# A change to a kernel

A Trainium2 kernel in Tile for eight cores. Each change is traced through the code before it is run; then its result is given, and at the end why.

## The inputs

From the reference program:

~~~python
D_MODEL = 1024
BATCH = 1
SEQ = 1024
DEPTH = 1
GDN_HEADS = 8
GDN_DK = 128
GDN_DV = 128
GDN_CONV = 4
GDN_CHUNK = 64
MLA_HEADS = 8
MLA_Q_RANK = 384
MLA_KV_RANK = 256
MLA_NOPE = 128
MLA_ROPE = 64
MLA_V = 128
ROPE_THETA = 10000.0
Q_BLOCK = 128
D_FF = 2816
FFN_CONV = 3
EPS = 1e-6
SPLIT_SIZES = (
    3 * GDN_HEADS * GDN_DK if GDN_DK == GDN_DV else 2 * GDN_HEADS * GDN_DK + GDN_HEADS * GDN_DV,
    GDN_HEADS * GDN_DV,
    GDN_HEADS,
    GDN_HEADS,
    MLA_Q_RANK,
    MLA_KV_RANK,
    MLA_ROPE,
    D_MODEL,
    D_MODEL,
)
D_IN = sum(SPLIT_SIZES)
kernel_name = "hybrid_gdn_mla_convffn_block"
_drawn_inputs = setup_float32
def setup_float32(seed: int = 0) -> dict:
    key = jax.random.key(0)
    ks = jax.random.split(key, 24)
    L, D = DEPTH, D_MODEL
    nrm = lambda k, shape, fan: jax.random.normal(k, shape, jnp.float32) * (fan ** -0.5)
    gain = lambda k, n: 1.0 + 0.05 * jax.random.normal(k, (L, n), jnp.float32)
    a_log = jnp.log(jax.random.uniform(ks[3], (L, GDN_HEADS), jnp.float32, 1.0, 16.0))
    dt = jnp.exp(jax.random.uniform(ks[4], (L, GDN_HEADS), jnp.float32, math.log(1e-3), math.log(1e-1)))
    dt_bias = dt + jnp.log(-jnp.expm1(-dt))
    return {
        "x": jax.random.normal(ks[0], (BATCH, SEQ, D), jnp.float32),
        "norm_mix_g": gain(ks[1], D),
        "w_in": nrm(ks[2], (L, D, D_IN), D),
        "conv_qkv_w": nrm(ks[5], (L, GDN_CONV, SPLIT_SIZES[0]), GDN_CONV),
        "gdn_a_log": a_log,
        "gdn_dt_bias": dt_bias,
        "gdn_norm_g": gain(ks[6], GDN_DV),
        "mla_q_norm_g": gain(ks[7], MLA_Q_RANK),
        "w_uq": nrm(ks[8], (L, MLA_Q_RANK, MLA_HEADS * (MLA_NOPE + MLA_ROPE)), MLA_Q_RANK),
        "mla_kv_norm_g": gain(ks[9], MLA_KV_RANK),
        "w_ukv": nrm(ks[10], (L, MLA_KV_RANK, MLA_HEADS * (MLA_NOPE + MLA_V)), MLA_KV_RANK),
        "w_o_gdn": nrm(ks[11], (L, GDN_HEADS * GDN_DV, D), GDN_HEADS * GDN_DV),
        "w_o_mla": nrm(ks[12], (L, MLA_HEADS * MLA_V, D), MLA_HEADS * MLA_V),
        "w_out": nrm(ks[13], (L, D, D), D),
        "norm_ffn_g": gain(ks[14], D),
        "w_up": nrm(ks[15], (L, D, 2 * D_FF), D),
        "conv_ffn_w": nrm(ks[16], (L, FFN_CONV, 2 * D_FF), FFN_CONV),
        "w_down": nrm(ks[17], (L, D_FF, D), D_FF),
        "norm_final_g": 1.0 + 0.05 * jax.random.normal(ks[18], (D,), jnp.float32),
    }
def setup_float32(seed=0):
    import zlib
    import numpy as np
    out = dict(_drawn_inputs(seed))
    spreads = {}
    factors = {'gdn_norm_g': 14.728, 'mla_q_norm_g': 8.0, 'mla_kv_norm_g': 8.0, 'norm_ffn_g': 5.809}
    for name, (base, spread) in spreads.items():
        noise = np.random.default_rng([zlib.crc32(name.encode()), seed]).standard_normal(out[name].shape)
        drawn = base * np.exp(spread * noise) if base else spread * noise
        out[name] = __import__('jax').numpy.asarray(drawn.astype(out[name].dtype))
    for name, factor in factors.items():
        out[name] = (out[name] * factor).astype(out[name].dtype)
    return out
def setup_inputs():
    return {k: jnp.asarray(v).astype(jnp.bfloat16) for k, v in setup_float32(0).items()}
~~~

## The kernel

This version passes the check below. Parts that the changes do not touch are left out, as marked.

~~~python
from contextlib import ExitStack
import numpy as np
import ml_dtypes
from concourse import mybir
import concourse.bass as bass
BF = mybir.dt.bfloat16
F = mybir.dt.float32
H = mybir.dt.float16
A = mybir.AluOpType
ACT = mybir.ActivationFunctionType
AX = mybir.AxisListType
GROUPS = [list(range(8))]
ALL = ("core_a", "core_b", "hbm")
NEG = -1.0e30
def input_shard_spec():
    return {
        "w_uq": (None, None, ALL),
        "w_ukv": (None, None, ALL),
        "gdn_a_log": (None, ALL),
        "gdn_dt_bias": (None, ALL),
    }
def _tables():
    p = np.arange(128)
    J, I = p[:, None], p[None, :]
    ident = (J == I).astype(np.float32)
    mask_u = np.where(J > I, NEG, 0.0)
    mask_q = np.where(J < I, NEG, 0.0)
# ... lines 28 to 42 left out
def kernel(tc, ins, outs):
# ... lines 44 to 51 left out
    SC = float((128 + 64) ** -0.5)
    with tc.sbuf_pool(name="cst", bufs=1) as C, tc.sbuf_pool(name="ring", bufs=6) as WR, \
# ... lines 54 to 57 left out
        E = phase0.enter_context(tc.sbuf_pool(name="early", bufs=1))
        phase = ExitStack()
        PX = phase.enter_context(tc.sbuf_pool(name="phx", bufs=1))
        phase1 = ExitStack()
        P1 = phase1.enter_context(tc.sbuf_pool(name="pha", bufs=1))
        def xs(name, dt=BF):
            return PX.tile([128, 1024], dt, name=name, tag="xs", bufs=9)
        def psa(dt=F):
            return PA.tile([128, 1024], dt, name="psa", tag="psa")
        def psb(dt=F):
            n = 512 if dt == F else 1024
            return PB.tile([128, n], dt, name="psb", tag="psb")
        def bc(ap, n):
            return ap.unsqueeze(2).to_broadcast([ap.shape[0], ap.shape[1], n])
        def bm(ap, n):
            return ap.unsqueeze(1).to_broadcast([ap.shape[0], n, ap.shape[1]])
        def v3(ap, n=128):
            return ap.rearrange("p (a b) -> p a b", b=n)
        def nosync(inst, other):
            tc.add_manual_dep(inst.ins, other.ins.name, mybir.DependencyInfo(
                mybir.DependencyClass.NoSync, mybir.DependencyReason.DATA), reason="issue order")
        def sync_on(inst, other):
            tc.add_manual_dep(inst.ins, other.ins.name, mybir.DependencyInfo(
                mybir.DependencyClass.Sync, mybir.DependencyReason.DATA), reason="after")
        nc.scalar.preload_act_table_set("natural_log_exp_and_others")
        cb = C.tile([128, cb_np.shape[1]], BF, name="cb")
        NR = 8 + 8 + 3 + 2 + 1 + 12
        rowp = C.tile([NR, 128], BF, name="rowp")
        rowf = C.tile([44, 3, 128], BF, name="rowf")
        hd = C.tile([128, 2], BF, name="hd")
        xo = W.tile([128, 1024], BF, name="xo")
        xh = W.tile([2, 1024], BF, name="xh")
        xt = [xs("x%d" % t) for t in range(8)]
        rtab = C.tile([128, 66], F, name="rtab")
        tri = C.tile([128, 128], F, name="tri")
# ... lines 93 to 107 left out
        wct = PX.tile([128, 8, 768], BF, name="wct", tag="wcs", bufs=1)
        wc = wct[:, :, 0:720]
        def sdma(**kw):
            late_dmas.append(nc.sync.dma_start(**kw))
        sdma(out=wc, in_=w_in[:, 4096:4816].rearrange("(k p) c -> p k c", p=128))
# ... lines 113 to 116 left out
        wq = P1.tile([128, 4, 8, 128], BF, name="wq")
# ... lines 118 to 120 left out
        wuq = W.tile([128, 3, 192], BF, name="wuq")
        sdma(out=wuq[:], in_=ins["w_uq"][0].rearrange("(k p) c -> p k c", p=128))
        wukv = W.tile([128, 2, 256], BF, name="wukv")
# ... lines 124 to 126 left out
        def ring(name):
            return WR.tile([128, 4, 1024], BF, name=name, tag="ring")
        def ring2(name, src):
            hs = []
            for i in range(2):
                t_ = ring(name + str(i))
                ringdma[name + str(i)] = nc.sync.dma_start(out=t_[:], in_=src[i * 512:(i + 1) * 512, :].rearrange("(k p) c -> p k c", p=128))
                hs.append(t_)
            return lambda k, c0, c1: hs[k // 4][:, k % 4, c0:c1]
# ... lines 136 to 139 left out
        w_ou = ring2("w_out", ins["w_out"][0])
        ident = cb[:, 0:128]
        identh = C.tile([128, 128], H, name="identh")
        late_dve.append(nc.vector.tensor_copy(identh[:], ident))
        mask_u = cb[:, 128:256]
        mask_q = cb[:, 256:384]
        lev = [cb[:, 384 + l * 128:512 + l * 128] for l in range(7)]
        rope = cb[:, 384 + 896:384 + 896 + 1024]
        onesb = C.tile([128, 128], BF, name="onesb")
        nc.gpsimd.memset(onesb[:], 1.0)
        onesn = C.tile([128, 128], BF, name="onesn")
        nc.gpsimd.memset(onesn[:], 1.0 / 128)
        onesf = C.tile([128, 128], F, name="onesf")
        nc.gpsimd.memset(onesf[:], 1.0)
        cst = C.tile([128, 4], F, name="cst")
# ... lines 155 to 158 left out
        def newton(out, in_, scale, eps):
            sh = list(in_.shape)
            v = SM.tile(sh, F, name="nv", tag="nv%d" % sh[-1])
            y = SM.tile(sh, F, name="ny", tag="ny%d" % sh[-1])
            t = SM.tile(sh, F, name="nt", tag="nt%d" % sh[-1])
            nc.vector.tensor_scalar(v[:], in_, scale, eps, A.mult, A.add)
            nc.vector.tensor_scalar(y[:].bitcast(mybir.dt.int32), v[:].bitcast(mybir.dt.int32), -0.5, 1597463007.0, A.mult, A.add)
            for i in range(2):
                nc.vector.scalar_tensor_tensor(t[:], y[:], -0.5, y[:], A.mult, A.mult)
                nc.vector.tensor_tensor(t[:], t[:], v[:], A.mult)
                last = nc.vector.scalar_tensor_tensor(out if i == 1 else y[:], t[:], 1.5, y[:], A.add, A.mult)
            return last
        pcol_ps = psb(BF)
        nc.tensor.transpose(pcol_ps[:, 0:NR], rowp[:], ident[0:NR, 0:NR])
        pcol = C.tile([128, NR], F, name="pcol")
        late_dve.append(nc.vector.tensor_copy(pcol[:], pcol_ps[:, 0:NR]))
        g_mix, g_ffn, g_q, g_kv = pcol[:, 0:8], pcol[:, 8:16], pcol[:, 16:19], pcol[:, 19:21]
        g_gdn = pcol[:, 21:22]
        ssx = C.tile([128, 4], F, name="ssx")
        nc.gpsimd.memset(ssx[:], 1.0)
        rx2 = C.tile([128, 2], F, name="rx2")
        rx1 = C.tile([128, 1], F, name="rx1")
        rx = C.tile([128, 8, 1], F, name="rx")
        junk = E.tile([128, 8, 128], F, name="junk0", tag="trig", bufs=1)[:].rearrange("p a b -> p (a b)")
        nc.scalar.activation(junk[:, 0:512], xo[:, 0:512], ACT.Square, accum_out=ssx[:, 0:1])
        nc.vector.scalar_tensor_tensor(junk[:, 512:1024], xo[:, 512:1024], 1.0, xo[:, 512:1024], A.mult, A.mult, accum_out=ssx[:, 1:2])
        nc.vector.tensor_tensor(ssx[:, 0:1], ssx[:, 0:1], ssx[:, 1:2], A.add)
        rx1_i = newton(rx1[:], ssx[:, 0:1], 1.0 / 1024, 1e-6)
        for d_ in late_dmas:
            sync_on(d_, rx1_i)
        for d_ in late_dve:
            nosync(d_, rx1_i)
        with tc.collective(replica_groups=GROUPS, shared_outs=[rx[:]], sems=1) as cc:
            inc = cc.remote_dma_broadcast_einops(rx[:], rx1[:], remote_sem=cc.sems[0], repeat="R p f -> S p R f")
            cc.wait_inc(cc.sems[0], inc, acquire=[rx[:]])
        nc.scalar.activation(junk[0:2, :], xh[:], ACT.Square, accum_out=ssx[0:2, 2:3])
        newton(rx2[0:2, 0:1], ssx[0:2, 2:3], 1.0 / 1024, 1e-6)
        dgx = P1.tile([128, 9, 128], H, name="dgx")
        dgh = P1.tile([2, 2], H, name="dgh")
        nc.vector.tensor_scalar(dgx[:, 8], ident, rx1[:, 0:1], None, A.mult)
        nc.vector.tensor_scalar(dgh[:], ident[0:2, 0:2], rx2[0:2, 0:1], None, A.mult)
        hT = P1.tile([128, 8, 1026], H, name="hT")
        nc.gpsimd.memset(hT[:, :, 0:2], 0.0)
        hTo = W.tile([128, 8, 130], H, name="hTo")
        for m0 in (0, 3, 6):
            nm_ = min(3, 8 - m0)
            ps = psb()
            for m in range(nm_):
                k = m0 + m
                nc.tensor.matmul(ps[:, m * 130:m * 130 + 2], xh[:, k * 128:(k + 1) * 128], dgh[:], start=True, stop=True)
                nc.tensor.matmul(ps[:, m * 130 + 2:(m + 1) * 130], xo[:, k * 128:(k + 1) * 128], dgx[:, 8], start=True, stop=True)
            nc.vector.tensor_tensor(hTo[:, m0:m0 + nm_], v3(ps[:, 0:nm_ * 130], 130), bc(g_mix[:, m0:m0 + nm_], 130), A.mult)
        diag = P1.tile([128, 12, 128], BF, name="diag")
        for c in range(3):
            for j in range(4):
                nc.gpsimd.tensor_scalar(diag[:, 4 * c + j], ident, pcol[:, 22 + 4 * c + j:23 + 4 * c + j], None, A.mult)
        for t in range(8):
            dgi = nc.vector.tensor_scalar(dgx[:, t], ident, rx[:, t], None, A.mult)
        for g in range(2):
            for k in range(8):
                ps = psb()
                for q in range(4):
                    nc.tensor.matmul(ps[:, q * 128:(q + 1) * 128], xt[4 * g + q][:, k * 128:(k + 1) * 128], dgx[:, 4 * g + q], start=True, stop=True)
                dst = hT[:, k, 2 + g * 512:2 + (g + 1) * 512]
                if k % 2 == 0 or k == 7:
                    nc.scalar.activation(dst, ps[:, 0:512], ACT.Copy, scale=g_mix[:, k:k + 1])
                else:
                    nc.vector.tensor_scalar(dst, ps[:, 0:512], g_mix[:, k:k + 1], None, A.mult)
        pab = psb()
        for n in range(8):
            for k in range(8):
                nc.tensor.matmul(pab[:, n * 16:(n + 1) * 16], hT[:, k, 2 + n * 128:130 + n * 128], wc[:, k, 0:16], start=k == 0, stop=k == 7)
        ab = C.tile([128, 8, 16], F, name="ab")
        nc.vector.tensor_copy(ab[:], v3(pab[:, 0:128], 16))
        abh = C.tile([128, 2, 8], F, name="abh")
        nc.vector.tensor_copy(abh[:, 0].unsqueeze(2), ab[:, :, bass.ds(pid, 1)])
        nc.vector.tensor_copy(abh[:, 1].unsqueeze(2), ab[:, :, bass.ds(pid + 8, 1)])
        pqk = psa()
        pq, pkv = pqk[:, 0:384], pqk[:, 512:832]
        for k in range(8):
            nc.tensor.matmul(pq[:, 0:384], hTo[:, k, 2:130], wc[:, k, 16:400], start=k == 0, stop=k == 7)
        for k in range(8):
            nc.tensor.matmul(pkv[:, 0:320], hTo[:, k, 2:130], wc[:, k, 400:720], start=k == 0, stop=k == 7)
        ssc = C.tile([128, 2], F, name="ssc")
        rc = C.tile([128, 2], F, name="rc")
        jc = xs("junk")
        nc.scalar.activation(jc[:, 0:384], pq[:, 0:384], ACT.Square, scale=float(384.0 ** -0.5), accum_out=ssc[:, 0:1])
        nc.scalar.activation(jc[:, 384:640], pkv[:, 0:256], ACT.Square, scale=1.0 / 16, accum_out=ssc[:, 1:2])
        newton(rc[:], ssc[:], 1.0, 1e-6)
        cn = xs("cn", H)
        nc.vector.tensor_scalar(cn[:, 0:384], pq[:, 0:384], rc[:, 0:1], None, A.mult)
        nc.vector.tensor_scalar(cn[:, 384:640], pkv[:, 0:256], rc[:, 1:2], None, A.mult)
        kp = C.tile([128, 4, 32], F, name="kp")
# ... lines 252 to 261 left out
        for j in range(6):
            nc.tensor.transpose(pt[:, j * 128:(j + 1) * 128], cn[:, j * 128:(j + 1) * 128], identh)
        cmy = W.tile([128, 768], H, name="cmy")
        nc.vector.tensor_tensor(v3(cmy[:, 0:640]), v3(pt[:, 0:640]), bc(pcol[:, 16:21], 128), A.mult)
        nc.vector.tensor_copy(cmy[:, 640:768], pt[:, 640:768])
        cT = W.tile([128, 8, 768], H, name="cT")
        with tc.collective(replica_groups=GROUPS, shared_outs=[cT[:]], sems=1) as cc:
            inc = cc.remote_dma_broadcast_einops(cT[:], cmy[:], remote_sem=cc.sems[0], repeat="R p f -> S p R f")
            cc.wait_inc(cc.sems[0], inc, acquire=[cT[:]], expected_ns=6000)
        probe = C.tile([128, 1], H, name="probe")
        probe_i = nc.gpsimd.tensor_copy(probe[:], cT[:, 0, 0:1])
        for wn in ("w_o_gdn", "w_o_mla", "w_out"):
            for i in range(2):
                sync_on(ringdma[wn + str(i)], probe_i)
        hdf = C.tile([128, 2], F, name="hdf")
        nosync(nc.vector.tensor_copy(hdf[:], hd[:]), dgi)
        ea = C.tile([128, 1], F, name="ea")
        ea_i = nc.scalar.activation(ea[:], hdf[:, 0:1], ACT.Exp)
        xa = C.tile([128, 4, 8], F, name="xa")
# ... lines 281 to 287 left out
        glog = C.tile([128, 8], F, name="glog")
        nc.vector.tensor_scalar(glog[:], xa[:, 3], ea[:], -1.0, A.mult, A.mult)
        trig = E.tile([128, 8, 128], F, name="trig", tag="trig", bufs=1)
# ... lines 291 to 293 left out
        gcol = C.tile([128, 8], F, name="gcol")
        nc.vector.tensor_copy(gcol[:], pgc[:, 0:8])
        ngc = C.tile([128, 8], F, name="ngc")
# ... lines 297 to 300 left out
        egr = E.tile([128, 1024], BF, name="egr")
# ... lines 302 to 304 left out
        gl = C.tile([128, 8], F, name="gl")
        nc.vector.tensor_copy(gl[:].unsqueeze(2), v3(pG[:])[:, :, 127:128])
        dT = E.tile([128, 1024], BF, name="dT")
        for n in range(8):
            nc.scalar.activation(dT[:, n * 128:(n + 1) * 128], pG[:, n * 128:(n + 1) * 128], ACT.Exp, bias=ngc[:, n:n + 1])
        egl = C.tile([128, 8], F, name="egl")
        nc.scalar.activation(egl[:], gl[:], ACT.Exp)
        ecol = C.tile([128, 8], F, name="ecol")
        nc.scalar.activation(ecol[:], gcol[:], ACT.Exp)
        dcol = C.tile([128, 8], F, name="dcol")
# ... lines 315 to 317 left out
        beta = C.tile([128, 8], F, name="beta")
        def project(c, nm):
            zp = P1.tile([128, 1028], BF, name="zp" + nm, tag="zp", bufs=3)
# ... lines 321 to 334 left out
            th = P1.tile([128, 1024], BF, name="th", tag="th", bufs=1)
# ... lines 336 to 338 left out
            s2 = W.tile([128, 1040], BF, name="act_" + nm, tag="wa", bufs=4)[:, 0:1024]
# ... lines 340 to 356 left out
        rk = C.tile([128, 8], F, name="rk")
# ... lines 358 to 360 left out
        rkb = C.tile([128, 3, 8], F, name="rkb")
# ... lines 362 to 376 left out
        U = xs("U")
        for g in range(2):
# ... lines 379 to 382 left out
            nc.vector.tensor_tensor(U[:, gs], ps[:], drk[:, gs], A.mult)
        def Uo_(l):
            uo = xs("Uo")
            (nc.vector if l < 2 else nc.gpsimd).tensor_tensor(v3(uo[:]), v3(U[:]), bm(lev[l], 8), A.mult)
            return uo
        Uo = [Uo_(0), Uo_(1)]
        T = [None, None]
        TT = [None, None]
        for g in range(2):
# ... lines 392 to 394 left out
            T[g] = PX.tile([128, 512], BF, name="T", tag="T", bufs=4)
            nc.vector.tensor_tensor(v3(T[g][:]), bm(ident, 4), v3(ps[:]), A.subtract)
            TT[g] = PX.tile([128, 512], BF, name="TT", tag="TT", bufs=4)
            nc.vector.tensor_tensor(v3(TT[g][:]), bm(ident, 4), v3(Uo[0][:, g * 512:(g + 1) * 512]), A.subtract)
        for l in range(1, 7):
            if l < 6:
                Uo.append(Uo_(l + 1))
            for g in range(2):
# ... lines 403 to 407 left out
                X = PX.tile([128, 512], BF, name="X", tag="X", bufs=3)
                nc.scalar.activation(X[:], ps[:], ACT.Copy, scale=-1.0)
                if l < 6:
# ... lines 411 to 415 left out
                    Tn = PX.tile([128, 512], BF, name="T", tag="T", bufs=4)
# ... lines 417 to 422 left out
                TTn = PX.tile([128, 512], BF, name="TT", tag="TT", bufs=4)
# ... lines 424 to 428 left out
        gg = W.tile([128, 1040], H, name="gg", tag="wa", bufs=4)[:, 0:1024]
        hg = C.tile([128, 1], F, name="hg")
        nc.vector.tensor_scalar(hg[:], g_gdn, 0.5, None, A.mult)
        ps = psa()
# ... lines 433 to 435 left out
        for g in range(2):
            gs = slice(g * 512, (g + 1) * 512)
            th = P1.tile([128, 512], H, name="thg", tag="thg", bufs=1)
# ... lines 439 to 442 left out
        phase1.close()
        S2 = phase1.enter_context(tc.sbuf_pool(name="phb", bufs=1, reuse_waits="tile"))
        rht = PX.tile([128, 8, 768], BF, name="rht", tag="wcs", bufs=1)
        vbk, kda, dq = rht[:, :, 0:256], rht[:, :, 256:512], rht[:, :, 512:768]
# ... lines 447 to 454 left out
        hb = C.tile([128, 8], F, name="hb")
# ... lines 456 to 468 left out
        qs = C.tile([128, 8], F, name="qs")
        nc.vector.tensor_copy(qs[:], pqs[:, 0:8])
        uw = S2.tile([128, 8, 256], BF, name="uw")
        PMT = S2.tile([128, 8, 256], BF, name="PMT")
# ... lines 473 to 492 left out
        S = [None]
        for n in range(7):
# ... lines 495 to 498 left out
            sn = S2.tile([128, 128], BF, name="S", tag="S", bufs=8)
            nc.vector.tensor_copy(sn[:], ps[:, 0:128])
            S.append(sn)
        so_a = W.tile([128, 8, 130], H, name="so_a")
        so_b = W.tile([128, 8, 130], H, name="so_b")
        for so in (so_a, so_b):
            nc.gpsimd.memset(so[:, 0, 0:2], 0.0)
        cfw = C.tile([128, 3, 44], F, name="cfw")
        for j in range(3):
            pf = psb(BF)
            nc.tensor.transpose(pf[:, 0:44], rowf[:, j], ident[0:44, 0:44])
            nc.vector.tensor_copy(cfw[:, j, 0:22], pf[:, 0:22])
            nc.vector.tensor_scalar(cfw[:, j, 22:44], pf[:, 22:44], 0.5, None, A.mult)
        sig = {}
        def branch(b):
            sg = W.tile([128, 8, 130], H, name="sig%d" % b)
            for m0 in (0, 6):
                ps = psa()
                nm_ = min(6, 8 - m0)
                for m in range(nm_):
                    o_ = (m // 3) * 512 + (m % 3) * 130
                    for k in range(8):
                        nc.tensor.matmul(ps[:, o_:o_ + 130], w_br[b](k, (m0 + m) * 128, (m0 + m + 1) * 128), hTo[:, k], start=k == 0, stop=k == 7)
                for b_ in range((nm_ + 2) // 3):
                    w_ = min(3, nm_ - 3 * b_)
                    ti = nc.scalar.activation(sg[:, m0 + 3 * b_:m0 + 3 * b_ + w_], v3(ps[:, b_ * 512:b_ * 512 + w_ * 130], 130), ACT.Tanh, scale=0.5)
                    for l_ in lnops:
                        nosync(ti, l_)
            nc.gpsimd.tensor_scalar(sg[:], sg[:], 0.5, 0.5, A.mult, A.add)
            sig[b] = sg
        branch(0)
        wsw = E.tile([128, 3, 128], BF, name="wsw")
# ... lines 531 to 533 left out
        qn = E.tile([128, 1024], H, name="qn")
        qp = E.tile([128, 1024], H, name="qp")
        kn = E.tile([128, 1024], H, name="kn")
        for nm, w_, r0, nj in (("kn", lambda j: wukv[:, j, 0:128], 3, 2), ("qn", lambda j: wuq[:, j, 0:128], 0, 3), ("qp", lambda j: wsw[:, j], 0, 3)):
            ps = psa()
            for g in range(2):
                for j in range(nj):
                    mm = nc.tensor.matmul(v3(ps[:, g * 512:(g + 1) * 512]), w_(j), cT[:, 4 * g:4 * g + 4, (r0 + j) * 128:(r0 + j + 1) * 128], start=j == 0, stop=j == nj - 1)
            if nm == "qp":
                nc.vector.tensor_tensor(qp[:], ps[:], rope, A.mult)
            else:
                nc.scalar.activation((kn if nm == "kn" else qn)[:], ps[:], ACT.Copy)
        vv = E.tile([128, 8, 128], BF, name="vv")
        ps = psa()
        for n in range(8):
            for j in range(2):
                nc.tensor.matmul(ps[:, n * 128:(n + 1) * 128], cT[:, n, (3 + j) * 128:(4 + j) * 128], wukv[:, j, 128:256], start=j == 0, stop=j == 1)
        nc.scalar.activation(vv[:], v3(ps[:]), ACT.Copy)
        wlate = []
        for k in range(8):
            t_ = xs("wlate%d" % k)
            nc.sync.dma_start(out=t_[:], in_=w_in[k * 128:(k + 1) * 128, 4816 + 1024:4816 + 2048])
            wlate.append(t_)
        w_br[1] = lambda k, c0, c1: wlate[k][:, c0:c1]
        mx = C.tile([128, 8, 4], F, name="mx")
        for i in (3, 7, 2, 6, 1, 5, 0, 4):
            nw = (i + 1) * 128
            ps = psa() if i >= 4 else psb()
            isl = slice(i * 128, (i + 1) * 128)
            for c0 in range(0, nw, 512):
                c1 = min(nw, c0 + 512)
                last = c1 == nw
                nc.tensor.matmul(ps[:, c0:c1], qn[:, isl], kn[:, c0:c1], start=True, stop=False)
                nc.tensor.matmul(v3(ps[:, c0:c1]), qp[:, isl], cT[:, c0 // 128:c1 // 128, 640:768], start=False, stop=not last)
            nc.tensor.matmul(ps[:, isl], ident, mask_q, start=False, stop=True)
            nc.vector.tensor_reduce(mx[:, i, 0:1], ps[:, 0:nw], AX.X, A.max)
            nc.vector.tensor_scalar(mx[:, i, 1:2], mx[:, i, 0:1], -SC, None, A.mult)
            pi = S2.tile([128, 1024], BF, name="pi", tag="pi", bufs=3)
            nc.scalar.activation(pi[:, 0:nw], ps[:, 0:nw], ACT.Exp, scale=SC, bias=mx[:, i, 1:2], accum_out=mx[:, i, 2:3])
            nc.vector.reciprocal(mx[:, i, 3:4], mx[:, i, 2:3])
            dgr = S2.tile([128, 128], H, name="dgr", tag="dgr", bufs=3)
            nc.vector.tensor_scalar(dgr[:], ident, mx[:, i, 3:4], None, A.mult)
            pT = S2.tile([128, 1024], BF, name="pT", tag="pT", bufs=3)
            for c0 in range(0, nw, 512):
                c1 = min(nw, c0 + 512)
                pp = psb()
                for j in range(c0 // 128, c1 // 128):
                    nc.tensor.matmul(pp[:, j * 128 - c0:(j + 1) * 128 - c0], pi[:, j * 128:(j + 1) * 128], dgr[:], start=True, stop=True)
                if c0 == 0:
                    nc.scalar.activation(pT[:, c0:c1], pp[:, 0:c1 - c0], ACT.Copy)
                else:
                    nc.vector.tensor_copy(pT[:, c0:c1], pp[:, 0:c1 - c0])
            pob = psb()
            for j in range(i + 1):
                nc.tensor.matmul(pob[:, 0:128], vv[:, j], pT[:, j * 128:(j + 1) * 128], start=j == 0, stop=j == i)
            nc.scalar.activation(so_b[:, i, 2:130], pob[:, 0:128], ACT.Copy)
        sob_i = nc.vector.tensor_copy(so_b[:, 1:8, 0:2], so_b[:, 0:7, 128:130])
        so_s = C.tile([128, 8], F, name="so_s")
        og = S2.tile([128, 1024], BF, name="og")
        osq = S2.tile([128, 512], BF, name="osq")
        for g in range(2):
            po = psb()
            for n in range(4 * g, 4 * g + 4):
                sl = slice((n % 4) * 128, (n % 4 + 1) * 128)
                if n > 0:
                    nc.tensor.matmul(po[:, sl], PMT[:, n, 128:256], S[n][:], start=True, stop=False)
                nc.tensor.matmul(po[:, sl], kda[:, n, 128:256], uw[:, n, 0:128], start=n == 0, stop=True)
            for n in range(4 * g, 4 * g + 4):
                sl = slice((n % 4) * 128, (n % 4 + 1) * 128)
                nc.scalar.activation(osq[:, sl], po[:, sl], ACT.Square, accum_out=so_s[:, n:n + 1])
            nc.vector.tensor_tensor(og[:, g * 512:(g + 1) * 512], po[:], gg[:, g * 512:(g + 1) * 512], A.mult)
        nc.vector.tensor_tensor(so_s[:], so_s[:], qs[:], A.add)
        ro = C.tile([128, 8], F, name="ro")
        newton(ro[:], so_s[:], 1.0 / 128, 5.12e-10)
        on_ = S2.tile([128, 1024], H, name="on_")
        pot = psb(H)
        for n in range(8):
            nc.vector.tensor_scalar(on_[:, n * 128:(n + 1) * 128], og[:, n * 128:(n + 1) * 128], ro[:, n:n + 1], None, A.mult)
            nc.tensor.transpose(pot[:, n * 128:(n + 1) * 128], on_[:, n * 128:(n + 1) * 128], identh)
        nc.vector.tensor_scalar(so_a[:, :, 2:130], v3(pot[:]), hg[:], None, A.mult)
        nc.vector.tensor_copy(so_a[:, 1:8, 0:2], so_a[:, 0:7, 128:130])
        branch(1)
        rec = []
        waits = []
        for so, nm in ((so_a, "ao_a"), (so_b, "ao_b")):
            ao = W.tile([128, 8, 130], H, name=nm)
            with tc.collective(replica_groups=GROUPS, shared_outs=[ao[:]], sems=1) as cc:
                inc = cc.remote_dma_broadcast_einops(ao[:], so[:], remote_sem=cc.sems[0], rearrange="R p S f -> S p R f")
                cc.wait_inc(cc.sems[0], inc, acquire=[ao[:]])
            rec.append(ao)
        phase1.close()
# ... lines 625 to 627 left out
        C2 = phase.enter_context(tc.sbuf_pool(name="phc2", bufs=1, reuse_waits="tile"))
        S2 = phase.enter_context(tc.sbuf_pool(name="phc3", bufs=1, reuse_waits="tile"))
        wd = []
        for gi in range(3):
            n = min(8, 22 - gi * 8)
            wd.append((C2 if gi < 2 else S2).tile([128, n, 1024], BF, name="wd%d" % gi))
        gfin = C2.tile([128, 1024], BF, name="gfin")
        mT = W.tile([128, 1040], H, name="mT", tag="wa", bufs=4)[:].rearrange("p (a b) -> p a b", b=130)
        yb = W.tile([128, 1040], H, name="yb", tag="wa", bufs=4)[:].rearrange("p (a b) -> p a b", b=130)
        first_ya = None
        for ph, (wt, ao) in enumerate(((w_oa, rec[0]), (w_ob, rec[1]))):
            for m0 in (0, 3, 6):
                nm_ = min(3, 8 - m0)
                ps = psb()
                for m in range(nm_):
                    for h in range(8):
                        mm = nc.tensor.matmul(ps[:, m * 130:(m + 1) * 130], wt(h, (m0 + m) * 128, (m0 + m + 1) * 128), ao[:, h], start=h == 0, stop=h == 7)
                        if ph == 1 and first_ya is None:
                            first_ya = mm
                pv3 = v3(ps[:, 0:nm_ * 130], 130)
                if ph == 0:
                    nc.vector.tensor_tensor(yb[:, m0:m0 + nm_], pv3, sig[0][:, m0:m0 + nm_], A.mult)
                else:
                    tm = SM.tile([128, 3, 130], H, name="tm", bufs=2)
                    nc.vector.tensor_tensor(tm[:, 0:nm_], pv3, sig[1][:, m0:m0 + nm_], A.mult)
                    nc.vector.tensor_tensor(mT[:, m0:m0 + nm_], tm[:, 0:nm_], yb[:, m0:m0 + nm_], A.add)
        x2T = C1.tile([128, 8, 130], BF, name="x2T")
        x2g = C1.tile([128, 8, 130], BF, name="x2g")
        x2s = C1.tile([128, 8, 130], BF, name="x2s")
        pss = psb()
        for m0 in (0, 3, 6):
            nm_ = min(3, 8 - m0)
            ps = psb()
            for m in range(nm_):
                k = m0 + m
                for h in range(8):
                    nc.tensor.matmul(ps[:, m * 130:(m + 1) * 130], w_ou(h, k * 128, (k + 1) * 128), mT[:, h], start=h == 0, stop=h == 7)
                    if h == 0:
                        nc.tensor.matmul(ps[:, m * 130:m * 130 + 2], xh[:, k * 128:(k + 1) * 128], ident[0:2, 0:2], start=False, stop=False)
                        nc.tensor.matmul(ps[:, m * 130 + 2:(m + 1) * 130], xo[:, k * 128:(k + 1) * 128], ident, start=False, stop=False)
            pv3 = v3(ps[:, 0:nm_ * 130], 130)
            nc.scalar.activation(x2s[:, m0:m0 + nm_], pv3, ACT.Square)
            nc.vector.tensor_copy(x2T[:, m0:m0 + nm_], pv3)
            for m in range(nm_):
                nc.scalar.activation(x2g[:, m0 + m], pv3[:, m], ACT.Copy, scale=g_ffn[:, m0 + m:m0 + m + 1])
        for k in range(8):
            nc.tensor.matmul(pss[:, 0:130], onesb[:], x2s[:, k], start=k == 0, stop=k == 7)
        r2 = C.tile([128, 130], H, name="r2")
        newton(r2[:], pss[:, 0:130], 1.0 / 1024, 1e-6)
        nc.vector.tensor_tensor(r2[:, 0:2], r2[:, 0:2], rtab[:, 64:66], A.mult)
        h2 = C1.tile([128, 8, 130], H, name="h2")
        nc.vector.tensor_tensor(h2[:], x2g[:], bm(r2[:], 8), A.mult)
        gT = C1.tile([128, 22, 128], H, name="gT")
        pd = psa()
        wup = ins["w_up"][0]
        def load_wd(gi):
            n = min(8, 22 - gi * 8)
            return nc.sync.dma_start(out=wd[gi][:], in_=ins["w_down"][0][gi * 1024:gi * 1024 + n * 128, :].rearrange("(k p) c -> p k c", p=128))
        sync_on(load_wd(0), sob_i)
        for gi in range(11):
            if gi == 4:
                sync_on(load_wd(1), sob_i)
            if gi == 9:
                sync_on(load_wd(2), sob_i)
                nc.sync.dma_start(out=gfin[:], in_=ins["norm_final_g"][:].unsqueeze(0).to_broadcast([128, 1024]))
            f0 = gi * 2
            wu = ring("wu%d" % gi)
            wuv = wu[:].rearrange("p a b -> p (a b)")
            ws = [wuv[:, 2048 * s_:2048 * (s_ + 1)].rearrange("p (k c) -> p k c", k=8) for s_ in range(2)]
            for s_ in range(2):
                wdma = nc.sync.dma_start(out=ws[s_], in_=wup[:, 2816 * s_ + f0 * 128:2816 * s_ + (f0 + 2) * 128].rearrange("(k p) c -> p k c", p=128))
                if gi < 2:
                    sync_on(wdma, sob_i)
            ub = S2.tile([128, 2, 2, 130], H, name="ub", tag="ub", bufs=3)
            t0 = S2.tile([128, 2, 2, 128], H, name="t0", tag="t0", bufs=2)
            t1 = S2.tile([128, 2, 2, 128], H, name="t1", tag="t1", bufs=2)
            t2 = S2.tile([128, 2, 2, 128], H, name="t2", tag="t2", bufs=2)
            for s_ in range(2):
                ps = psb()
                for m in range(2):
                    for k in range(8):
                        nc.tensor.matmul(ps[:, m * 130:(m + 1) * 130], ws[s_][:, k, m * 128:(m + 1) * 128], h2[:, k], start=k == 0, stop=k == 7)
                nc.scalar.activation(ub[:, s_], v3(ps[:, 0:260], 130), ACT.Copy)
                for m in range(2):
                    ft = f0 + m + 22 * s_
                    nc.scalar.activation(t2[:, s_, m], ps[:, m * 130 + 2:(m + 1) * 130], ACT.Copy, scale=cfw[:, 2, ft:ft + 1])
                    nc.vector.tensor_scalar(t0[:, s_, m], ub[:, s_, m, 0:128], cfw[:, 0, ft:ft + 1], None, A.mult)
                    (nc.vector if s_ == 1 and m == 1 else nc.gpsimd).tensor_scalar(t1[:, s_, m], ub[:, s_, m, 1:129], cfw[:, 1, ft:ft + 1], None, A.mult)
            fl = lambda ap: ap.rearrange("p a b c -> p (a b c)")
            nc.vector.tensor_tensor(fl(t0[:]), fl(t0[:]), fl(t1[:]), A.add)
            nc.vector.tensor_tensor(fl(t0[:]), fl(t0[:]), fl(t2[:]), A.add)
            th = S2.tile([128, 2, 128], H, name="fth", tag="fth", bufs=2)
            nc.scalar.activation(th[:], t0[:, 0], ACT.Tanh, scale=0.5)
            sl_ = S2.tile([128, 2, 128], H, name="fsl", tag="fsl", bufs=2)
            nc.vector.scalar_tensor_tensor(sl_[:], th[:], 1.0, t0[:, 0], A.add, A.mult)
            nc.vector.tensor_tensor(gT[:, f0:f0 + 2], sl_[:], t0[:, 1], A.mult)
        ssf = C.tile([128, 2], F, name="ssf")
        rf = C.tile([128, 1], F, name="rf")
        jf = C1.tile([128, 1024], BF, name="jf")
        fo0 = S2.tile([128, 512], BF, name="fo0")
        fo1 = S2.tile([128, 514], BF, name="fo1")
        all0 = S2.tile([128, 8, 512], BF, name="all0")
        all1 = S2.tile([128, 8, 514], BF, name="all1")
        out3 = outs[0][0].rearrange("(r p) f -> p r f", p=128)
        for g in range(2):
            gs = slice(g * 512, (g + 1) * 512)
            for f in range(22):
                nc.tensor.matmul(pd[:, gs], gT[:, f], wd[f // 8][:, f % 8, gs], start=f == 0, stop=False)
            for e in range(4 * g, 4 * g + 4):
                nc.tensor.matmul(pd[:, e * 128:(e + 1) * 128], x2T[:, e, 2:130], ident, start=False, stop=e % 4 == 3)
            nc.scalar.activation(jf[:, gs], pd[:, gs], ACT.Square, accum_out=ssf[:, g:g + 1])
            if g == 0:
                nc.vector.tensor_tensor(fo0[:], pd[:, gs], gfin[:, gs], A.mult)
                with tc.collective(replica_groups=GROUPS, shared_outs=[all0[:]], sems=1) as cc:
                    inc = cc.remote_dma_broadcast_einops(all0[:], fo0[:], remote_sem=cc.sems[0], repeat="R p f -> S p R f")
                    cc.wait_inc(cc.sems[0], inc, acquire=[all0[:]])
        nc.vector.tensor_tensor(ssf[:, 0:1], ssf[:, 0:1], ssf[:, 1:2], A.add)
        newton(rf[:], ssf[:, 0:1], 1.0 / 1024, 1e-6)
        nc.vector.tensor_copy(fo1[:, 512:513], rf[:])
        nc.vector.tensor_tensor(fo1[:, 513:514], rf[:], fo1[:, 512:513], A.subtract)
        nc.vector.scalar_tensor_tensor(fo1[:, 0:512], pd[:, 512:1024], rf[:], gfin[:, 512:1024], A.mult, A.mult)
        with tc.collective(replica_groups=GROUPS, shared_outs=[all1[:]], sems=1) as cc:
            inc = cc.remote_dma_broadcast_einops(all1[:], fo1[:], remote_sem=cc.sems[0], repeat="R p f -> S p R f")
            cc.wait_inc(cc.sems[0], inc, acquire=[all1[:]])
        nc.sync.dma_start(out=out3[:, :, 512:1024], in_=all1[:, :, 0:512])
        rall = C.tile([128, 8, 1], F, name="rall")
# ... lines 754 to 759 left out
~~~

## The check

Each version is built for the chip and then run in the instruction-level simulator with its race detector on. The run must end, and the outputs must be finite and agree with the reference within bounds. A version can fail by a data race, a semaphore race, a deadlock, NaN or inf, wrong values, a read of memory that it has not written, or a refusal by the build. The simulator fills memory that was never written with NaN and refuses most reads of bytes that still belong to an earlier tile. Tile gives a tile its slot at its first write; tiles of one tag take their slots in the order in which the code first writes them, while other ready work may be reordered; a deadlock over slots is found when the kernel is built.

## Change 1, to the kernel above

~~~diff
--- before.py
+++ after.py
@@ -190,7 +190,7 @@
             nosync(d_, rx1_i)
         with tc.collective(replica_groups=GROUPS, shared_outs=[rx[:]], sems=1) as cc:
             inc = cc.remote_dma_broadcast_einops(rx[:], rx1[:], remote_sem=cc.sems[0], repeat="R p f -> S p R f")
-            cc.wait_inc(cc.sems[0], inc, acquire=[rx[:]])
+            cc.wait_inc(cc.sems[0], inc, acquire=[rx[:]], expected_ns=1500)
         nc.scalar.activation(junk[0:2, :], xh[:], ACT.Square, accum_out=ssx[0:2, 2:3])
         newton(rx2[0:2, 0:1], ssx[0:2, 2:3], 1.0 / 1024, 1e-6)
         dgx = P1.tile([128, 9, 128], H, name="dgx")
@@ -199,6 +199,22 @@
         nc.vector.tensor_scalar(dgh[:], ident[0:2, 0:2], rx2[0:2, 0:1], None, A.mult)
         hT = P1.tile([128, 8, 1026], H, name="hT")
         nc.gpsimd.memset(hT[:, :, 0:2], 0.0)
+        diag = P1.tile([128, 12, 128], BF, name="diag")
+        for c in range(3):
+            for j in range(4):
+                nc.gpsimd.tensor_scalar(diag[:, 4 * c + j], ident, pcol[:, 22 + 4 * c + j:23 + 4 * c + j], None, A.mult)
+        for t in range(8):
+            dgi = nc.vector.tensor_scalar(dgx[:, t], ident, rx[:, t], None, A.mult)
+        for g in range(2):
+            for k in range(8):
+                ps = psb()
+                for q in range(4):
+                    nc.tensor.matmul(ps[:, q * 128:(q + 1) * 128], xt[4 * g + q][:, k * 128:(k + 1) * 128], dgx[:, 4 * g + q], start=True, stop=True)
+                dst = hT[:, k, 2 + g * 512:2 + (g + 1) * 512]
+                if k % 2 == 0 or k == 7:
+                    nc.scalar.activation(dst, ps[:, 0:512], ACT.Copy, scale=g_mix[:, k:k + 1])
+                else:
+                    nc.vector.tensor_scalar(dst, ps[:, 0:512], g_mix[:, k:k + 1], None, A.mult)
         hTo = W.tile([128, 8, 130], H, name="hTo")
         for m0 in (0, 3, 6):
             nm_ = min(3, 8 - m0)
@@ -208,22 +224,6 @@
                 nc.tensor.matmul(ps[:, m * 130:m * 130 + 2], xh[:, k * 128:(k + 1) * 128], dgh[:], start=True, stop=True)
                 nc.tensor.matmul(ps[:, m * 130 + 2:(m + 1) * 130], xo[:, k * 128:(k + 1) * 128], dgx[:, 8], start=True, stop=True)
             nc.vector.tensor_tensor(hTo[:, m0:m0 + nm_], v3(ps[:, 0:nm_ * 130], 130), bc(g_mix[:, m0:m0 + nm_], 130), A.mult)
-        diag = P1.tile([128, 12, 128], BF, name="diag")
-        for c in range(3):
-            for j in range(4):
-                nc.gpsimd.tensor_scalar(diag[:, 4 * c + j], ident, pcol[:, 22 + 4 * c + j:23 + 4 * c + j], None, A.mult)
-        for t in range(8):
-            dgi = nc.vector.tensor_scalar(dgx[:, t], ident, rx[:, t], None, A.mult)
-        for g in range(2):
-            for k in range(8):
-                ps = psb()
-                for q in range(4):
-                    nc.tensor.matmul(ps[:, q * 128:(q + 1) * 128], xt[4 * g + q][:, k * 128:(k + 1) * 128], dgx[:, 4 * g + q], start=True, stop=True)
-                dst = hT[:, k, 2 + g * 512:2 + (g + 1) * 512]
-                if k % 2 == 0 or k == 7:
-                    nc.scalar.activation(dst, ps[:, 0:512], ACT.Copy, scale=g_mix[:, k:k + 1])
-                else:
-                    nc.vector.tensor_scalar(dst, ps[:, 0:512], g_mix[:, k:k + 1], None, A.mult)
         pab = psb()
         for n in range(8):
             for k in range(8):
@@ -555,39 +555,6 @@
             nc.sync.dma_start(out=t_[:], in_=w_in[k * 128:(k + 1) * 128, 4816 + 1024:4816 + 2048])
             wlate.append(t_)
         w_br[1] = lambda k, c0, c1: wlate[k][:, c0:c1]
-        mx = C.tile([128, 8, 4], F, name="mx")
-        for i in (3, 7, 2, 6, 1, 5, 0, 4):
-            nw = (i + 1) * 128
-            ps = psa() if i >= 4 else psb()
-            isl = slice(i * 128, (i + 1) * 128)
-            for c0 in range(0, nw, 512):
-                c1 = min(nw, c0 + 512)
-                last = c1 == nw
-                nc.tensor.matmul(ps[:, c0:c1], qn[:, isl], kn[:, c0:c1], start=True, stop=False)
-                nc.tensor.matmul(v3(ps[:, c0:c1]), qp[:, isl], cT[:, c0 // 128:c1 // 128, 640:768], start=False, stop=not last)
-            nc.tensor.matmul(ps[:, isl], ident, mask_q, start=False, stop=True)
-            nc.vector.tensor_reduce(mx[:, i, 0:1], ps[:, 0:nw], AX.X, A.max)
-            nc.vector.tensor_scalar(mx[:, i, 1:2], mx[:, i, 0:1], -SC, None, A.mult)
-            pi = S2.tile([128, 1024], BF, name="pi", tag="pi", bufs=3)
-            nc.scalar.activation(pi[:, 0:nw], ps[:, 0:nw], ACT.Exp, scale=SC, bias=mx[:, i, 1:2], accum_out=mx[:, i, 2:3])
-            nc.vector.reciprocal(mx[:, i, 3:4], mx[:, i, 2:3])
-            dgr = S2.tile([128, 128], H, name="dgr", tag="dgr", bufs=3)
-            nc.vector.tensor_scalar(dgr[:], ident, mx[:, i, 3:4], None, A.mult)
-            pT = S2.tile([128, 1024], BF, name="pT", tag="pT", bufs=3)
-            for c0 in range(0, nw, 512):
-                c1 = min(nw, c0 + 512)
-                pp = psb()
-                for j in range(c0 // 128, c1 // 128):
-                    nc.tensor.matmul(pp[:, j * 128 - c0:(j + 1) * 128 - c0], pi[:, j * 128:(j + 1) * 128], dgr[:], start=True, stop=True)
-                if c0 == 0:
-                    nc.scalar.activation(pT[:, c0:c1], pp[:, 0:c1 - c0], ACT.Copy)
-                else:
-                    nc.vector.tensor_copy(pT[:, c0:c1], pp[:, 0:c1 - c0])
-            pob = psb()
-            for j in range(i + 1):
-                nc.tensor.matmul(pob[:, 0:128], vv[:, j], pT[:, j * 128:(j + 1) * 128], start=j == 0, stop=j == i)
-            nc.scalar.activation(so_b[:, i, 2:130], pob[:, 0:128], ACT.Copy)
-        sob_i = nc.vector.tensor_copy(so_b[:, 1:8, 0:2], so_b[:, 0:7, 128:130])
         so_s = C.tile([128, 8], F, name="so_s")
         og = S2.tile([128, 1024], BF, name="og")
         osq = S2.tile([128, 512], BF, name="osq")
@@ -605,13 +572,59 @@
         nc.vector.tensor_tensor(so_s[:], so_s[:], qs[:], A.add)
         ro = C.tile([128, 8], F, name="ro")
         newton(ro[:], so_s[:], 1.0 / 128, 5.12e-10)
-        on_ = S2.tile([128, 1024], H, name="on_")
-        pot = psb(H)
-        for n in range(8):
-            nc.vector.tensor_scalar(on_[:, n * 128:(n + 1) * 128], og[:, n * 128:(n + 1) * 128], ro[:, n:n + 1], None, A.mult)
-            nc.tensor.transpose(pot[:, n * 128:(n + 1) * 128], on_[:, n * 128:(n + 1) * 128], identh)
-        nc.vector.tensor_scalar(so_a[:, :, 2:130], v3(pot[:]), hg[:], None, A.mult)
-        nc.vector.tensor_copy(so_a[:, 1:8, 0:2], so_a[:, 0:7, 128:130])
+        mx = C.tile([128, 8, 4], F, name="mx")
+        pis = {}
+        def scores(i):
+            nw = (i + 1) * 128
+            ps = psa() if i >= 4 else psb()
+            isl = slice(i * 128, (i + 1) * 128)
+            for c0 in range(0, nw, 512):
+                c1 = min(nw, c0 + 512)
+                last = c1 == nw
+                nc.tensor.matmul(ps[:, c0:c1], qn[:, isl], kn[:, c0:c1], start=True, stop=False)
+                nc.tensor.matmul(v3(ps[:, c0:c1]), qp[:, isl], cT[:, c0 // 128:c1 // 128, 640:768], start=False, stop=not last)
+            nc.tensor.matmul(ps[:, isl], ident, mask_q, start=False, stop=True)
+            nc.vector.tensor_reduce(mx[:, i, 0:1], ps[:, 0:nw], AX.X, A.max)
+            nc.vector.tensor_scalar(mx[:, i, 1:2], mx[:, i, 0:1], -SC, None, A.mult)
+            pi = S2.tile([128, nw], BF, name="pi%d" % i)
+            nc.scalar.activation(pi[:, 0:nw], ps[:, 0:nw], ACT.Exp, scale=SC, bias=mx[:, i, 1:2], accum_out=mx[:, i, 2:3])
+            nc.vector.reciprocal(mx[:, i, 3:4], mx[:, i, 2:3])
+            dgr = S2.tile([128, 128], H, name="dgr%d" % i)
+            nc.vector.tensor_scalar(dgr[:], ident, mx[:, i, 3:4], None, A.mult)
+            pis[i] = (pi, dgr)
+        def attend(i):
+            nw = (i + 1) * 128
+            pi, dgr = pis[i]
+            pT = S2.tile([128, 1024], BF, name="pT", tag="pT", bufs=3)
+            for c0 in range(0, nw, 512):
+                c1 = min(nw, c0 + 512)
+                pp = psb()
+                for j in range(c0 // 128, c1 // 128):
+                    nc.tensor.matmul(pp[:, j * 128 - c0:(j + 1) * 128 - c0], pi[:, j * 128:(j + 1) * 128], dgr[:], start=True, stop=True)
+                if c0 == 0:
+                    nc.scalar.activation(pT[:, c0:c1], pp[:, 0:c1 - c0], ACT.Copy)
+                else:
+                    nc.vector.tensor_copy(pT[:, c0:c1], pp[:, 0:c1 - c0])
+            pob = psb()
+            for j in range(i + 1):
+                mm = nc.tensor.matmul(pob[:, 0:128], vv[:, j], pT[:, j * 128:(j + 1) * 128], start=j == 0, stop=j == i)
+            nc.scalar.activation(so_b[:, i, 2:130], pob[:, 0:128], ACT.Copy)
+            return mm
+        order = (7, 3, 6, 2, 5, 1, 4, 0)
+        for t in range(10):
+            if t < 8:
+                scores(order[t])
+            if t >= 2:
+                mm = attend(order[t - 2])
+            if t == 6:
+                    on_ = S2.tile([128, 1024], H, name="on_")
+                    pot = psb(H)
+                    for n in range(8):
+                        nc.vector.tensor_scalar(on_[:, n * 128:(n + 1) * 128], og[:, n * 128:(n + 1) * 128], ro[:, n:n + 1], None, A.mult)
+                        nc.tensor.transpose(pot[:, n * 128:(n + 1) * 128], on_[:, n * 128:(n + 1) * 128], identh)
+                    nc.vector.tensor_scalar(so_a[:, :, 2:130], v3(pot[:]), hg[:], None, A.mult)
+                    nc.vector.tensor_copy(so_a[:, 1:8, 0:2], so_a[:, 0:7, 128:130])
+        sob_i = nc.vector.tensor_copy(so_b[:, 1:8, 0:2], so_b[:, 0:7, 128:130])
         branch(1)
         rec = []
         waits = []
@@ -642,8 +655,8 @@
                 for m in range(nm_):
                     for h in range(8):
                         mm = nc.tensor.matmul(ps[:, m * 130:(m + 1) * 130], wt(h, (m0 + m) * 128, (m0 + m + 1) * 128), ao[:, h], start=h == 0, stop=h == 7)
-                        if ph == 1 and first_ya is None:
-                            first_ya = mm
+                        if first_ya is None:
+                            first_ya = y0_i = mm
                 pv3 = v3(ps[:, 0:nm_ * 130], 130)
                 if ph == 0:
                     nc.vector.tensor_tensor(yb[:, m0:m0 + nm_], pv3, sig[0][:, m0:m0 + nm_], A.mult)
@@ -683,12 +696,15 @@
         def load_wd(gi):
             n = min(8, 22 - gi * 8)
             return nc.sync.dma_start(out=wd[gi][:], in_=ins["w_down"][0][gi * 1024:gi * 1024 + n * 128, :].rearrange("(k p) c -> p k c", p=128))
-        sync_on(load_wd(0), sob_i)
+        def after_exch(d_):
+            sync_on(d_, sob_i)
+            sync_on(d_, y0_i)
+        after_exch(load_wd(0))
         for gi in range(11):
             if gi == 4:
-                sync_on(load_wd(1), sob_i)
+                after_exch(load_wd(1))
             if gi == 9:
-                sync_on(load_wd(2), sob_i)
+                after_exch(load_wd(2))
                 nc.sync.dma_start(out=gfin[:], in_=ins["norm_final_g"][:].unsqueeze(0).to_broadcast([128, 1024]))
             f0 = gi * 2
             wu = ring("wu%d" % gi)
@@ -697,7 +713,7 @@
             for s_ in range(2):
                 wdma = nc.sync.dma_start(out=ws[s_], in_=wup[:, 2816 * s_ + f0 * 128:2816 * s_ + (f0 + 2) * 128].rearrange("(k p) c -> p k c", p=128))
                 if gi < 2:
-                    sync_on(wdma, sob_i)
+                    after_exch(wdma)
             ub = S2.tile([128, 2, 2, 130], H, name="ub", tag="ub", bufs=3)
             t0 = S2.tile([128, 2, 2, 128], H, name="t0", tag="t0", bufs=2)
             t1 = S2.tile([128, 2, 2, 128], H, name="t1", tag="t1", bufs=2)
~~~

### Trace

1. The diff, hunk by hunk.
 - The `rx` collective's `wait_inc` gains `expected_ns=1500`. It has the same semaphore, `inc` and `acquire`.
 - `diag`, the eight `dgx[:, t]` writes and the sixteen `hT` groups move ahead of `hTo`. They touch psb slots, `xt`, `rx`, `pcol` and `g_mix`.
 - The attention loop leaves its place before `so_s`, so the GDN output (`po`, `osq`, `og`, `ro`) now precedes it.
 - The attention is split into `scores` and `attend`. `pi` and `dgr` lose their tags with three slots and become `pi%d` and `dgr%d`. The order becomes 7,3,6,2,5,1,4,0, and `on_`/`pot`/`so_a` sit inside trip t == 6.
 - `first_ya = y0_i = mm` is taken at ph 0 instead of ph 1.
 - `after_exch` adds a sync on `y0_i` to the three `wd` loads and to the `wu0`/`wu1` loads.

2. `expected_ns=1500`. Does it alter what is waited for? The call still passes `cc.sems[0]`, `inc` and `acquire=[rx[:]]`. The `cT` wait already passes the same argument with 6000. The readers `dgx[:, t]` depend on `rx` through `acquire`. The number can move schedule positions, but dependencies still bound every reader.

3. The moved `hT` block. Reads and their writers:
 - `dgx[:, 4*g+q]` is written by the vector loop directly above, from `rx` after its wait.
 - `xt` is loaded earlier.
 - `pcol` is written by the late copy, and `g_mix` is a view of it.
 - `hT[:, :, 0:2]` is set by the memset just above.
 
 Trip g=0,k=0 writes ps columns 0:512 and copies to `hT[:, 0, 2:514]`. Trip g=1,k=7 copies to `hT[:, 7, 514:1026]`, exactly the end of 1026.
 `hTo` then reads `dgx[:, 8]` and `dgh`, both written earlier. Can a psb slot cycle arise, since the `hT` groups now precede the `hTo` groups? Each `hT` ps is released by one scalar or vector copy that needs only `g_mix`. The groups wait for peers' `rx`, and each peer sends `rx1` before any of this. No arrow runs back from `hT` to `hTo`. `pab` needs `hT` only, and `pqk` needs `hTo`; both come later in the code.
 `dgi` is still bound before `nosync(... hdf ..., dgi)`. The xs slots: eight `xt` plus `jc` make nine, and `cn` reuses an `xt` slot, whose readers are matmuls written earlier. This closes.

4. GDN output before attention. It reads `PMT`, `S[n]`, `kda`, `uw`, `gg` and `qs`, all produced before `branch(0)`. `S` has length 8 (one None plus seven), and n=7 reads `S[7]`. Nothing in it used an attention result. `po` for g=0 fills four 128-column slices of one bank. For n=0 the only matmul starts and stops; for n=1..3 the first matmul starts and the next stops, and each group is finished before the next one starts. These flags are unaltered.

5. Does `pi%d` share one slot? `pi = S2.tile([128, nw], BF, name="pi%d" % i)` has no tag, and the pool has `bufs=1`. If the variable name were the tag, `scores(3)` would wait for `pi7`'s release. That release comes in `attend(7)`, which the code reaches only at t=2, after `scores(6)` at t=2: a cycle over one slot.
 Evidence on the tag: `wd0` and `wd1` come from `C2` with `bufs=1`, from one expression not assigned to any variable and differing only in `name`. Both are live together in the `pd` matmuls, since each g reads `wd[f // 8]` across all f. So distinct names yield distinct tags, and eight `pi` and eight `dgr` get their own slots.

6. Space in `phb`, per partition. `pi`: 2·128·(1+...+8) = 9216 bytes, against 3·2048 = 6144. `dgr`: 8·256 = 2048, against 768. Growth is 4352 bytes.
 The printed `phb` sum: `uw` 4096, `PMT` 4096, `S` 2048, `pi` 9216, `dgr` 2048, `pT` 6144, `og` 2048, `osq` 1024, `on_` 2048, together 32768. The printed `pha` tiles that occupied this region before: `wq` 8192, `dgx` 2304, `hT` 16416, `diag` 3072, `zp` 3·2056 = 6168, `th` 2048, `thg` 1024, together 39224 before `dgh`. `phb` is opened after `phase1.close()`, so it stays 6456 bytes below what already fitted. Tile declarations in omitted lines cannot be counted; the printed ones leave room.

7. The attention trips by hand.
 - t=0: `scores(7)`: nw=1024, psa, two banks. Chunk 0 stops with the qp matmul; chunk 512 stays open until the mask matmul on 896:1024 stops it. `pi7` is [128,1024].
 - t=1: `scores(3)`: psb, 512 columns, one bank.
 - t=2: `scores(6)`, then `attend(7)`: two `pp` of four blocks, `pT` fully written, and `pob` over j=0..7.
 - t=6: `scores(4)`: nw=640, `pi4` is [128,640], mask at 512:640. Then `attend(5)`, then `on_`/`pot`.
 - t=9: `attend(0)`: one block.
 
 Attends cover order[0..7], so every `so_b[:, i, 2:130]` is written. `so_b[:, 0, 0:2]` has its memset. Each `pi` is read only up to nw, and each `pT` only up to what its own trip wrote.

8. PSUM slots. The buffer counts of PA and PB are in omitted lines. Could any count deadlock? Taking the psb order: ps(3), then pp, pp, pob of 7, then ps(2), pp, pob of 3, and so on. `ps` is released by max and Exp, both using only that trip's data. `pp` is released by its copy, and `pob` by its scalar copy. `pot` is released by the `so_a` write, whose inputs `on_`, `identh` and `hg` are earlier. During `pot`'s life no later psb is required. None of these tiles waits for one written after it, so code-order allocation completes. `pT` with three slots behaves likewise.

9. Python scope. `scores` and `attend` see `S2` as `phb`, since it is rebound only after both are called. `mm` inside `attend` is local and returned. `pis[i]` is filled two trips before its use. `sob_i` exists before `after_exch` runs.

10. `y0_i`. `first_ya` starts as None, so the first matmul at ph=0 sets both names. Does making sync-queue loads wait for it create a cycle? `y0_i` needs `ao_a`, the first `w_oa` ring half and a psb slot. `ao_a` needs peers' `so_a`. The `w_oa` loads and the `wlate` loads come earlier on the sync queue. `wd` and `wu` feed only the FFN, which is downstream of `mT`. The ring holds six: the `w_oa`, `w_ob` and `w_ou` pairs fill it by then, so `wu0` and `wu1` reuse the `w_oa` slots after its matmuls, making the `y0_i` edge partly redundant. The old sync on `sob_i` is kept. No cycle forms.

11. Waits removed with the old block. `pi` and `dgr` slot-reuse waits vanish together with the reuse. `sob_i` still follows all eight `so_b` copies. `so_a`'s halo copy follows its main write. The later pools use `reuse_waits="tile"`, so overlays on the larger `phb` tiles wait on their readers. The collectives keep the order `ao_a`, `ao_b` on every core.

12. Weighing. No fault is established. The riskiest new access is the untagged `pi%d` living across two trips. It is closed by the `name="wd%d" % gi` tiles in a `bufs=1` pool, which already coexist. The remaining doubt is space or PSUM slots in omitted lines. The version is forecast to pass.

Verdict before the run: it passes the check (chance of passing: 88 in 100).

### Result

The version passed the check.

## Why change 1 passed

A near version deadlocked:

~~~text
concourse.bass_interp.DeadlockException: Deadlock detected!
Tile psa_1601 (needed by I-1602, InstMatmult from kernel.py::593) is waiting for a slot of tag 'psa' (without tag= or offset=, a tile's tag is its name) of pool 'psa' (bufs=2); all of that tag's slots are held by psa_1485, psa_1545.
If the tiles on a line above must be live at the same time, raise bufs= for their tag or give some of them another tag.
Core 0, ins I-1443, InstMatmult from kernel.py::579 deadlocked waiting for instruction I-1599, InstMatmult from kernel.py::619 to start in instruction I-1443
[cut]
~~~

From that version to this one:

~~~diff
--- before.py
+++ after.py
@@ -573,13 +573,4 @@
         ro = C.tile([128, 8], F, name="ro")
         newton(ro[:], so_s[:], 1.0 / 128, 5.12e-10)
-        on_ = S2.tile([128, 1024], H, name="on_")
-        pot = psb(H)
-        for n in range(8):
-            nc.vector.tensor_scalar(on_[:, n * 128:(n + 1) * 128], og[:, n * 128:(n + 1) * 128], ro[:, n:n + 1], None, A.mult)
-            tr_ = nc.tensor.transpose(pot[:, n * 128:(n + 1) * 128], on_[:, n * 128:(n + 1) * 128], identh)
-            if n == 0:
-                pot_i = tr_
-        nc.vector.tensor_scalar(so_a[:, :, 2:130], v3(pot[:]), hg[:], None, A.mult)
-        nc.vector.tensor_copy(so_a[:, 1:8, 0:2], so_a[:, 0:7, 128:130])
         mx = C.tile([128, 8, 4], F, name="mx")
         pis = {}
@@ -596,8 +587,8 @@
             nc.vector.tensor_reduce(mx[:, i, 0:1], ps[:, 0:nw], AX.X, A.max)
             nc.vector.tensor_scalar(mx[:, i, 1:2], mx[:, i, 0:1], -SC, None, A.mult)
-            pi = S2.tile([128, 1024], BF, name="pi", tag="pi", bufs=3)
+            pi = S2.tile([128, nw], BF, name="pi%d" % i)
             nc.scalar.activation(pi[:, 0:nw], ps[:, 0:nw], ACT.Exp, scale=SC, bias=mx[:, i, 1:2], accum_out=mx[:, i, 2:3])
             nc.vector.reciprocal(mx[:, i, 3:4], mx[:, i, 2:3])
-            dgr = S2.tile([128, 128], H, name="dgr", tag="dgr", bufs=3)
+            dgr = S2.tile([128, 128], H, name="dgr%d" % i)
             nc.vector.tensor_scalar(dgr[:], ident, mx[:, i, 3:4], None, A.mult)
             pis[i] = (pi, dgr)
@@ -626,6 +617,12 @@
             if t >= 2:
                 mm = attend(order[t - 2])
-                if t == 5:
-                    nosync(pot_i, mm)
+            if t == 6:
+                    on_ = S2.tile([128, 1024], H, name="on_")
+                    pot = psb(H)
+                    for n in range(8):
+                        nc.vector.tensor_scalar(on_[:, n * 128:(n + 1) * 128], og[:, n * 128:(n + 1) * 128], ro[:, n:n + 1], None, A.mult)
+                        nc.tensor.transpose(pot[:, n * 128:(n + 1) * 128], on_[:, n * 128:(n + 1) * 128], identh)
+                    nc.vector.tensor_scalar(so_a[:, :, 2:130], v3(pot[:]), hg[:], None, A.mult)
+                    nc.vector.tensor_copy(so_a[:, 1:8, 0:2], so_a[:, 0:7, 128:130])
         sob_i = nc.vector.tensor_copy(so_b[:, 1:8, 0:2], so_b[:, 0:7, 128:130])
         branch(1)
~~~

The easiest place to break was where `pot` takes its slot among the psb tiles. The task's rule is that tiles of one tag are first written in code order.

In the near version `pot = psb(H)` stood before the attention loop, yet `nosync(pot_i, mm)` held its first write until an attention matmul had started. The message says I-1443 (::579) waits for I-1599 (::619) to start. Counting lines in the diff makes ::579 the transpose and ::619 the `pob` matmul. Counting instructions and tiles makes I-1599 the last matmul of `attend(2)`. That call needs `pp` and `pob`, psb tiles later than `pot`, so the wait closes a cycle.

The psa line is likely a consequence. By the same count psa_1485, psa_1545 and psa_1601 belong to `scores(6)`, `scores(5)` and `scores(4)`. `ps` of `scores(3)` sits behind `pot`, so `pi3` is not written. The shared tag "pi" then holds up `pi6`, and neither Exp frees its psa tile. No printed line names psb.

The new version writes `pot` at `if t == 6:`, after `attend(5)`, without the nosync. Its inputs `og`, `ro` and `identh` are produced earlier. The per-tile `name="pi%d" % i` also removes the pi link. Changing only the tags would leave the `pot` cycle (not run).

On a chip. No chip run of this version is shown, and a pass in the simulator leaves that open.

The trace in hindsight. The forecast was right. Step 8 decided it: "`pot` is released by the `so_a` write, whose inputs `on_`, `identh` and `hg` are earlier", with code-order slots and no edge back.

Step 5 is false in its hypothetical "a cycle over one slot": `attend(7)` reads `pi7`, `dgr7` and `vv`, neither `pi3` nor `pi6`, so one pi slot alone closes no cycle. Its conclusion stands, and the message confirms it: without tag= or offset=, a tile's tag is its name.

The sums in step 6 recount to 32768, 39224 and 6456. Steps 6 and 10 leaned on left-out lines for unseen tiles and ring use, while step 8 argued for any PB slot count; the pass settles that this build fits and finishes.

To carry over. When an issue-order edge delays a tile's first write, check whether the instruction it waits for needs a tile of the same tag that the code writes later; the tag named in the deadlock message may be only a consequence.
